# A change to a kernel

A Trainium2 kernel in raw Bass. Each change is traced through the code before it is run; then its result is given, and at the end why.

## The inputs

From the reference program:

~~~python
D_MODEL = 1024
BATCH = 1
SEQ = 1024
DEPTH = 2
GRID_W = 64
CTX_LEN = 256
NORM_EPS = 1e-6
ROPE_BASE = 10000.0
Q_BLOCK = 128
MLA_HEADS = 6
MLA_Q_RANK = 256
MLA_KV_RANK = 128
MLA_NOPE = 64
MLA_ROPE = 32
MLA_V = 64
MLA_WIDTH = MLA_HEADS * MLA_V
MLA_SCALE = (MLA_NOPE + MLA_ROPE) ** -0.5
SWA_HEADS = 6
SWA_KV_HEADS = 2
SWA_REP = SWA_HEADS // SWA_KV_HEADS
SWA_HEAD_DIM = 64
SWA_WINDOW = 128
SWA_WIDTH = SWA_HEADS * SWA_HEAD_DIM
SWA_SCALE = SWA_HEAD_DIM ** -0.5
CONV_CH = 256
CONV_K = 3
MIX_WIDTH = MLA_WIDTH + SWA_WIDTH + CONV_CH
IN_SPLITS = (MLA_Q_RANK, MLA_KV_RANK, MLA_ROPE, SWA_WIDTH, SWA_KV_HEADS * SWA_HEAD_DIM, SWA_KV_HEADS * SWA_HEAD_DIM, CONV_CH, CONV_CH, CONV_CH)
IN_WIDTH = sum(IN_SPLITS)
N_EXPERTS = 16
EXPERT_FF = 512
EC_CAPACITY_FACTOR = 2
N_MOD = 6
DEPTH_2 = 1
CHUNK = 64
PLE_DIM = 256
ROPE_THETA = 10000.0
GLA_HEADS = 4
GLA_WIDTH = D_MODEL // 2
GLA_DK = GLA_WIDTH // 2 // GLA_HEADS
GLA_DV = GLA_WIDTH // GLA_HEADS
GLA_GATE_RANK = 16
def setup_inputs(seed=0):
    out = dict(first_inputs(seed))
    for name, value in second_inputs(seed + 1).items():
        if name != "x":
            out[name + "_2"] = value
    return out
def setup_inputs(seed=0):
    import zlib
    import numpy as np
    out = dict(_drawn_inputs(seed))
    spreads = {}
    factors = {'norm1_g': 4.116,
     'mla_q_norm_g': 8.0,
     'mla_kv_norm_g': 8.0,
     'swa_sink': 8.0,
     'norm2_g': 4.761,
     'b_a_2': 2.957,
     'lam_q2_2': 8.0,
     'lam_k2_2': 8.0,
     'norm_ple_2': 3.056}
    for name, (base, spread) in spreads.items():
        noise = np.random.default_rng([zlib.crc32(name.encode()), seed]).standard_normal(out[name].shape)
        drawn = base * np.exp(spread * noise) if base else spread * noise
        out[name] = __import__('jax').numpy.asarray(drawn.astype(out[name].dtype))
    for name, factor in factors.items():
        out[name] = (out[name] * factor).astype(out[name].dtype)
    return out
~~~

## The kernel

This version passes the check below. Parts that the changes do not touch are left out, as marked.

~~~python
from contextlib import ExitStack, contextmanager
import math
import numpy as np
# ... lines 4 to 9 stand in the diff
ALU = mybir.AluOpType
ACT = mybir.ActivationFunctionType
AX = mybir.AxisListType
P = 128
D = 1024
KD = D // P
NCTX, NLAT = 256, 1024
NT = NCTX + NLAT
TT = NT // P
CT = NCTX // P
EPS = 1e-6
LAYERS = 2
NE, FF = 16, 512
CAP_L, CAP_C = 2 * NLAT // NE, 2 * NCTX // NE
SLOTS = CAP_L + CAP_C
# ... lines 25 to 27 left out
ALL = [(0, NCTX), (NCTX, 512), (NCTX + 512, 512)]
LAT = ALL[1:]
XT0 = 0
HT0 = XT0 + KD * NT
PR0 = HT0 + KD * NT
FREE0 = PR0 + 15 * NT
ARENA = 50000
# ... lines 35 to 39 left out
class Links:
    def __init__(self, eng, sem):
        self.eng, self.sem, self.n, self.base = eng, sem, 0, 0
    def __call__(self, ins):
        self.n += 1
        ins.then_inc(self.sem, 1)
        self.eng.wait_ge(self.sem, self.base + self.n)
class Kernel:
    def __init__(self, nc, ctx, aps, columns):
        self.nc, self.a, self.v = nc, aps, columns
        dram = lambda name, *shape: nc.dram_tensor(name, shape, F32, kind="Internal").ap()
# ... lines 51 to 56 stand in the diff
        self.pools = [[ctx.enter_context(nc.semaphore(f"stage{k}_{i}")) for i in range(44)] for k in range(2)]
        self.swdge = [[ctx.enter_context(nc.semaphore(f"rows{l}_{i}")) for i in range(7)] for l in range(LAYERS)]
        self.turn = 0
        def const(name, shape, dt=F32):
            return ctx.enter_context(nc.sbuf_tensor(name, shape, dt))
        self.ident = const("ident", [P, P])
        self.ones = const("ones", [P, P])
        self.vec = const("vec", [P, aps["vec"].shape[1]])
        self.bmask = const("bmask", [P, 3 * P], BF16)
        self.cond = const("cond", [P, 2 * KD])
        self.cond_e = const("cond_e", [P, 2 * KD])
        self.mods = const("mods", [P, LAYERS * 6 * KD, 2])
        self.dec, self.blast = const("dec", [P, 2 * 16]), const("blast", [P, 2 * 16])
# ... lines 70 to 86 stand in the diff
        mine, before = self.pools[self.turn % 2], self.pools[(self.turn + 1) % 2]
        left = list(mine)
        with nc.Block(no_gpsimd_drain=True) as block:
            if self.turn:
                @block.gpsimd
                def _(pool):
                    pool.sem_clear(range(before[0].num, before[-1].num + 1))
            yield block, (lambda n=1: left.pop(0) if n == 1 else [left.pop(0) for _ in range(n)])
        self.turn += 1
def loop(eng, n, body):
    body(0, True)
    if n > 1:
        with eng.Fori(1, n) as i:
            body(i, False)
def linear(k, M, KT, chunks, w_tile, rhs, evac, engines, wide=P, wring=FREE0, before=None, more=None):
    C = len(chunks)
    ring = k.at(wring, 2, KT * wide)
    with k.stage() as (block, sem):
        loaded, full, free = sem(2), sem(2 * C), sem(2 * C)
        own = {"act": sem(), "dve": sem()}
        pre = sem()
        if more:
            more(block, sem)
# ... lines 110 to 113 left out
            def body(i, first, js=(0, 1)):
                for j in js:
                    if not first:
                        sp.wait_ge(full[j * C + C - 1], i)
                    sp.dma_start(ring[:, j, :], w_tile(2 * i + j)).then_inc(loaded[j], 16)
# ... lines 119 to 133 left out
        def drain(eng, name):
            link = Links(eng, own[name])
            def body(i, first, js=(0, 1)):
                n0 = link.n
# ... lines 138 to 152 left out
            def _(act):
                drain(act, "act")
        if "dve" in engines:
            @block.vector
            def _(dve):
                drain(dve, "dve")
# ... lines 159 to 164 left out
def pick(T, m, t0, n, rows=slice(0, P)):
# ... lines 166 to 168 left out
def tile_of(W, m):
    if isinstance(m, int):
        return W[m]
    return W[sl(m)].rearrange("a p n -> p (a n)")
class Modulation:
    GROUPS, SLOTS, G = 12, 4, 4
    def __init__(self, k, l, sem, at, banks, columns):
        self.k, self.l = k, l
        self.ring = k.at(at, self.SLOTS, KD * 512)
        self.rows = k.at(at + self.SLOTS * KD * 512, 2, 512)
        self.banks, self.columns = banks, columns
        self.loaded, self.made, self.taken, self.turned, self.own = sem(self.SLOTS), sem(), sem(), sem(), sem()
    def groups(self, eng, body, start=0):
        loop(eng, self.GROUPS // self.SLOTS, lambda i, first: [body(i, j, first) for j in range(self.SLOTS)])
    def load(self, sp, which="all"):
        def body(i, j, first):
            if not first:
                sp.wait_ge(self.made, self.SLOTS * i + j - self.SLOTS + 1)
            sp.dma_start(self.ring[:, j, :], tile_of(self.k.a["ada_w"], self.GROUPS * self.l + self.SLOTS * i + j))\
              .then_inc(self.loaded[j], 16)
# ... lines 189 to 217 left out
        def body(i, j, first):
            g = self.SLOTS * i + j
            act.wait_ge(self.made, g + 1)
            if not first or j >= 2:
                act.wait_ge(self.turned, g - 1)
            act.activation(self.rows[0:2, j % 2, :], self.k.bank[self.banks[j % 2]][0:2, :], ACT.Copy).then_inc(self.taken, 1)
# ... lines 224 to 226 left out
        link = Links(dve, self.own)
# ... lines 228 to 255 left out
        def _(pe):
            pe.wait_ge(cond_set, 1)
            pe.wait_ge(ld, 48)
            m.multiply(pe)
        @block.scalar
        def _(act):
            act.wait_ge(ld2, 16)
            act.activation(e[:, :], x[:, :], ACT.Exp, scale=-1.0).then_inc(ex, 1)
            m.take(act)
# ... lines 265 to 275 left out
def to_features(k, src, tiles, t0, out, stage_at, engines=("act", "dve")):
    rows = k.at(stage_at, 2, D)
    srcv = src.rearrange("(t p) n -> t p n", p=P)
    with k.stage() as (block, sem):
        loaded, full, free = sem(2), sem(4), sem(4)
        @block.sync
        def _(sp):
            def body(i, first):
                for j in range(2):
                    if not first:
                        sp.wait_ge(full[2 * j + 1], i)
                    sp.dma_start(rows[:, j, :], tile_of(srcv, 2 * i + j)).then_inc(loaded[j], 16)
            loop(sp, tiles // 2, body)
        @block.tensor
        def _(pe):
            def body(i, first):
                for j in range(2):
                    pe.wait_ge(loaded[j], 16 * i + 16)
                    for q in range(2):
                        b = 2 * j + q
                        if not first:
                            pe.wait_ge(free[b], i)
# ... lines 298 to 300 left out
                        mm.then_inc(full[b], 1)
            loop(pe, tiles // 2, body)
        def drain(eng, qs):
            def body(i, first):
                for j in range(2):
                    for q in qs:
                        b = 2 * j + q
                        eng.wait_ge(full[b], i + 1)
                        out(eng, q, t0 + (2 * i + j) * P, k.bank[b], free[b])
            loop(eng, tiles // 2, body)
        if engines[0] == "act":
            @block.scalar
            def _(act):
                drain(act, (0,))
        @block.vector
        def _(dve):
            drain(dve, (1,) if engines[0] == "act" else (0, 1))
def copy(eng, out, in_):
# ... lines 319 to 385 stand in the diff
def prepare(k, l, with_ctx):
    PR = k.at(PR0, 15, NT)
    MIX = k.at(HT0, KD, NT)
    SV = k.at(SV0, NT // P, P)
# ... lines 390 to 396 left out
    with k.stage() as (block, sem):
        ld, swapped, used, tfull, tfree, own, own2, z, y = [sem() for _ in range(9)]
        @block.sync
        def _(sp):
            for dst, src in ((cos, "swa_cos"), (sin, "swa_sin"), (mcos, "mla_cos"), (msin, "mla_sin"), (swap, "swap32")):
                sp.dma_start(dst, k.a[src]).then_inc(ld, 16)
# ... lines 403 to 415 left out
        def _(act):
            for g in range(3):
                act.wait_ge(tfull, g + 1)
                n = min(4, NT // P - 4 * g)
                act.activation(SV[:, 4 * g:4 * g + n, :], k.bank[g][:, 0:n * P].rearrange("p (a b) -> p a b", b=P), ACT.Copy)
# ... lines 421 to 458 left out
def attention(k, n_it, scale, nk, qcols, kcols, load_q, chunks, v, out, sink=None, at_=TAB0):
    H, B = 6, 12
# ... lines 461 to 469 left out
    cols, wide = [], 0
    for n, _ in chunks:
# ... lines 472 to 489 left out
        def _(pool):
            def body(pool, i, first, last):
                for j in range(2):
                    if not first:
                        pool.wait_ge(s_full, B * (i - 1) + H * j + H)
                    load_q(pool, i, j, q[:, j, :], kk[:, j, :]).then_inc(q_in, 1)
            steps(body)(pool)
# ... lines 497 to 651 left out
    PR, MIX, SV = k.at(PR0, 15, NT), k.at(HT0, KD, NT), k.at(SV0, NT // P, P)
# ... lines 653 to 658 left out
        pe.matmul(to, idb, mask, start=False, stop=True, skip_group_check=True)
# ... lines 660 to 678 left out
    block = lambda i, j: 2 * i + j + 1
# ... lines 680 to 698 left out
def latent_projections(k, l, with_ctx):
    PR = k.at(PR0, 15, NT)
    QT, KT, V = k.at(XT0, 6, NT), k.at(KT0, 6, NT), k.at(V0, NT // P, 384)
    cos, sin = k.at(FREE0 + 512, NLAT), k.at(FREE0 + 512 + NLAT, NLAT)
    tmp = k.at(FREE0 + 512 + 2 * NLAT, 2, 512)
    chunks = ALL if with_ctx else LAT
# ... lines 705 to 727 left out
    with k.stage() as (block, sem):
        ld, full, out_a, out_v = sem(), sem(), sem(), sem()
        @block.sync
        def _(sp):
            sp.dma_start(w, k.a["w_uv"][l]).then_inc(ld, 16)
        @block.tensor
        def _(pe):
            pe.wait_ge(ld, 16)
            for t in range(NT // P):
                if t >= 8:
                    pe.wait_ge(out_a, 1 + (t - 8) // 2) if t % 2 == 0 else pe.wait_ge(out_v, 1)
                pe.matmul(k.bank[t % 8][:, 0:384], PR[:, CKV, t * P:(t + 1) * P], w, start=True, stop=True).then_inc(full, 1)
        def drain(eng, odd, out):
            for h in range(odd, 6, 2):
                copy(eng, KT[64:96, h, :], PR[64:96, KR, :])
            for t in range(odd, NT // P, 2):
                eng.wait_ge(full, t + 1)
                copy(eng, V[:, t, :], k.bank[t % 8][:, 0:384]).then_inc(out, 1)
        @block.scalar
        def _(act):
            drain(act, 0, out_a)
        @block.vector
        def _(dve):
            drain(dve, 1, out_v)
def latent_attention(k, l, with_ctx):
    QT, KT, V, MIX = k.at(XT0, 6, NT), k.at(KT0, 6, NT), k.at(V0, NT // P, 384), k.at(HT0, KD, NT)
    def run(n_it, t0, keys):
# ... lines 755 to 757 left out
        def part(c0, n):
            return n, lambda pe, to, q, kk, h, i, j: pe.matmul(
                to, q[0:96, h * P:(h + 1) * P], KT[0:96, h, c0:c0 + n], start=True, stop=True)
        attention(k, n_it, MLA_SCALE, keys // P, 6 * P, 0, load,
                  [part(c0, min(512, keys - c0)) for c0 in range(0, keys, 512)],
                  lambda t, h, i, j: V[:, t, h * 64:(h + 1) * 64],
                  lambda i, j: MIX[:, 0:3, sl(tok(i, j), P)], at_=FREE0)
    run(NLAT // P // 2, NCTX, NT)
    if with_ctx:
        run(1, 0, NCTX)
def mixed(k, l, with_ctx):
# ... lines 769 to 781 stand in the diff
            eng.wait_ge(pre, 16)
        x = pick(XT, m, t0, n)
        g = gate(m, t0) if gate else None
        if g is None:
# ... lines 786 to 804 stand in the diff
        zeroed, set_ = k.swdge[l][6], sem()
        @block.gpsimd
        def _(pool):
            pool.memset(zeros, 0.0).then_inc(set_, 1)
            pool.wait_ge(set_, 1)
            t = acc.shape[0] // P
# ... lines 811 to 817 stand in the diff
    norm(k, lat, lat, 1, ALL, lambda kt, t0: vcol("kv_norm", l), None, width=128, at_=TAB0)
    cq = PR[:, CQ:CQ + 2, :]
    norm(k, cq, cq, 2, rest, lambda kt, t0: vcol("q_norm", 2 * l + kt), None, width=256, at_=TAB0)
# ... lines 821 to 824 left out
    return gain(1)
# ... lines 826 to 828 left out
def route(k, l, with_ctx):
    HT = k.at(HT0, KD, NT)
# ... lines 831 to 833 left out
    work = k.at(o + 200, NT)
# ... lines 835 to 842 left out
    with k.stage() as (block, sem):
        ld, full, free, sent = sem(), sem(4), sem(4), sem(2)
        m1 = Modulation(k, l + 1, sem, PR0 + 5000, (2, 3), 1) if l + 1 < LAYERS else None
        lg, sub, ex, aff, afft, top, picked, back, own = [sem() for _ in range(9)]
# ... lines 847 to 898 left out
        def _(act):
            out_rows(act, 0)
            act.wait_ge(sub, 1)
            act.activation(sm[:, tiles[0]:, :], sm[:, tiles[0]:, :], ACT.Exp).then_inc(ex, 1)
            if m1:
                m1.take(act)
# ... lines 905 to 941 left out
def experts(k, l, with_ctx):
    ring = k.at(HT0, 2, 12 * 1024)
    o = HT0 + 24 * 1024
    W = SLOTS if with_ctx else CAP_L
# ... lines 946 to 961 left out
    def pairs(eng, body):
        body(0, True, False)
        with eng.Fori(1, N2 - 1) as i:
            body(i, False, False)
        body(N2 - 1, False, True)
    with k.stage() as (block, sem):
        w_gu, w_d, idx_set, aff_set, gate_set = sem(2), sem(2), sem(), sem(), sem()
        gate = k.at(SEL0 + 5 * NE + 4, 9)
# ... lines 970 to 1095 left out
        def _(act):
            take_x(act, 0, 0, GA, x_act)
            def body(i, first, last):
                for j in range(2):
# ... lines 1100 to 1111 left out
                    for h in range(2):
                        act.wait_ge(y_full, YF * e + h + (2 if with_ctx else 1))
                        act.activation(ys[:, j, 512 * h:512 * h + 512], k.bank[5 + h][:, :], ACT.Copy,
                                       scale=aslot[:, j:j + 1]).then_inc(y_act, 1)
# ... lines 1116 to 1136 left out
def combine(k, l, with_ctx):
    XT = k.at(XT0, KD, NT)
    def part(tiles, t0):
        def add(eng, q, tok, bank, free):
# ... lines 1141 to 1143 left out
            ins.then_inc(free, 1)
# ... lines 1145 to 1148 left out
def second_half(k, l, gain):
    with_ctx = l < LAYERS - 1
    XT, HT = k.at(XT0, KD, NT), k.at(HT0, KD, NT)
# ... lines 1152 to 1155 left out
GH, GC = 4, 64
NCH = NLAT // GC
LT = NLAT // P
DH, DSCALE = 4, 64 ** -0.5
LAM_INIT = 0.8 - 0.6 * math.exp(0.0)
FFT = 22
GQ, GK, GA, GV, GG, DQ, DK, DV = 0, 2, 4, 5, 9, 13, 17, 21
NPROJ = 25
END2 = PR0 + NPROJ * NLAT
def latent(v):
    return v[:, :, NCTX:NT]
def project2(k):
# ... lines 1168 to 1178 stand in the diff
    wa, keep, dec = k.at(END2, 256), k.at(END2 + 256, NLAT), k.dec
    with k.stage() as (block, sem):
        ld, zf, zs, ab, ex, ln, own, ebs, kds, kde = [sem() for _ in range(10)]
        q, kk = PR[:, GQ:GQ + 2, :], PR[:, GK:GK + 2, :]
        @block.sync
        def _(sp):
            sp.dma_start(wa[0:16, :], k.a["w_a_up_2"]).then_inc(ld, 16)
            sp.dma_start(keep, k.a["chunk_keep"]).then_inc(ld, 16)
        @block.tensor
        def _(pe):
            pe.wait_ge(ld, 32)
            for f in range(2):
                for c in range(2):
                    pe.matmul(k.bank[2 * f + c][:, :], wa[0:16, f * P:(f + 1) * P], PR[0:16, GA, 512 * c:512 * c + 512],
                              start=True, stop=True).then_inc(zf, 1)
        @block.scalar
        def _(act):
            for f in range(2):
                for c in range(2):
                    act.wait_ge(zf, 2 * f + c + 1)
                    act.activation(b[:, f, 512 * c:512 * c + 512], k.bank[2 * f + c][:, :], ACT.Identity,
                                   bias=k.vec[:, k.v["b_a"] + f:k.v["b_a"] + f + 1]).then_inc(zs, 1)
            act.wait_ge(ab, 1)
            act.activation(eb, eb, ACT.Exp, scale=-1.0).then_inc(ex, 1)
# ... lines 1203 to 1239 left out
def linear_attention(k):
    PR, MIX = k.at(PR0, NPROJ, NLAT), k.at(HT0, KD, NT)
    kd, qb, kb = k.at(XT0, 2, NLAT), k.at(XT0 + 3 * 2048, 2, NLAT), k.at(XT0 + 4 * 2048, 2, NLAT)
    V = k.at(XT0 + 2048, LT, 512)
# ... lines 1244 to 1249 left out
        ld, vt, vt_a, vt_d, s_ready, af, aset, ofull, oout, dsf, own, zer = [sem() for _ in range(12)]
        @block.sync
        def _(sp):
            sp.dma_start(keepf, k.a["fwd_keep"]).then_inc(ld, 16)
            sp.dma_start(keepb, k.a["bwd_keep"]).then_inc(ld, 16)
# ... lines 1255 to 1351 left out
    pos, sn, cs, t1 = (k.at(XT0 + 1024 * n, NLAT) for n in range(4))
# ... lines 1353 to 1361 left out
        ld, own, red, trig, swapped, used, le, ls = [sem() for _ in range(8)]
        @block.sync
        def _(sp):
            sp.dma_start(pos.bitcast(I32), k.a["positions_2"].to_broadcast([P, NLAT])).then_inc(ld, 16)
            sp.dma_start(swap, k.a["swap32"]).then_inc(ld, 16)
            sp.dma_start(inv, k.a["rot_2"]).then_inc(ld, 16)
# ... lines 1368 to 1420 left out
def differential_attention(k):
    PR, MIX = k.at(PR0, NPROJ, NLAT), k.at(HT0, KD, NT)
# ... lines 1423 to 1428 left out
    N = len(units)
    with k.stage() as (block, sem):
        ld, vt, vt_a, s_full, nbs, ps, own, w1, w2, tfull, t_a, t_d, of, oo, fs, rec = [sem() for _ in range(16)]
        @block.sync
        def _(sp):
            sp.dma_start(cmask, k.a["chunk_mask"]).then_inc(ld, 16)
# ... lines 1435 to 1510 left out
        def _(pool):
            for n, (h, i) in enumerate(units):
                p1 = pr[:, n % 2, 1, 0:(i + 1) * P]
                pool.wait_ge(fs, n + 1)
                pool.tensor_scalar(p1, p1, st[:, n % 2, 1, 3:4], None, ALU.mult).then_inc(w1, 1)
        @block.vector
        def _(dve):
# ... lines 1518 to 1526 left out
            for n, (h, i) in enumerate(units):
# ... lines 1528 to 1536 left out
                dve.scalar_tensor_tensor(p0, p0, s0[:, 3:4], p1, ALU.mult, ALU.subtract).then_inc(w2, 1)
# ... lines 1538 to 1543 left out
def gate_linear(k):
    PR, MIX = k.at(PR0, NPROJ, NLAT), k.at(HT0, KD, NT)
    with k.stage() as (block, sem):
        g = sem()
        @block.scalar
        def _(act):
            for h in range(GH):
                act.activation(PR[:, GG + h, :], PR[:, GG + h, :], ACT.Silu).then_inc(g, 1)
        @block.vector
        def _(dve):
            for h in range(GH):
# ... lines 1555 to 1595 stand in the diff
                            act.wait_ge(conv, 2 * i + j - 1)
                        act.activation(U[:, j, 2 + 512 * c:514 + 512 * c], k.bank[2 * j + c][:, :], ACT.Copy)\
# ... lines 1598 to 1614 stand in the diff
                    link(dve.tensor_scalar(y, U[:, j, 2:NLAT + 2], tap(2, m), bias(m), ALU.mult, ALU.add))
                    link(dve.scalar_tensor_tensor(y, U[:, j, 1:NLAT + 1], tap(1, m), y, ALU.mult, ALU.add))
                    dve.scalar_tensor_tensor(y, U[:, j, 0:NLAT], tap(0, m), y, ALU.mult, ALU.add).then_inc(conv, 1)
                dve.wait_ge(gel, i + 1)
                dve.wait_ge(conv, 2 * i + 2)
# ... lines 1620 to 1628 stand in the diff
    project2(k)
    decays(k)
    linear_attention(k)
    rotary2(k)
    differential_attention(k)
    g = MIX[:, 0:GH, :]
    norm(k, g, g, GH, LAT, vcol("gla_norm"), None, at_=XT0, width=P, each=True)
    d = MIX[:, GH:GH + DH, :]
# ... lines 1637 to 1655 stand in the diff
    def evac_p(eng, m, t0, n, bank, link, free, pre):
        g = pick(G, m, t0 - NCTX, n)
        x = pick(XT, m, t0, n)
        link(eng.tensor_tensor(g, bank[:, 0:n], g, ALU.mult))
        eng.tensor_tensor(x, x, g, ALU.add).then_inc(free, 1)
    linear(k, KD, 2, LAT, lambda m: tile_of(k.a["w_ple_proj_2"], m), lambda kt, t0, n: PP[:, kt, t0 - NCTX:t0 - NCTX + n],
           evac_p, ["dve", "dve"], before=load_p)
    norm(k, XT, XT, KD, LAT, vcol("norm_final"), None)
    with k.stage() as (block, sem):
        out = sem()
        @block.sync
        def _(sp):
            sp.dma_start(k.a["out"], latent(XT)).then_inc(out, 16)
            sp.wait_ge(out, 16)
def layouts(i):
    f = lambda n: np.asarray(i[n])
    def tiles(w, cols, wide):
# ... lines 1673 to 1675 left out
        M = w.shape[1] // wide
# ... lines 1677 to 1689 left out
    r["w_in"] = np.stack([tiles(f("w_in")[l], cols, P) for l in range(LAYERS)])
# ... lines 1691 to 1700 left out
    r["w_o"] = np.stack([tiles(f("w_o")[l][rows], None, P) for l in range(LAYERS)])
# ... lines 1702 to 1734 left out
    off, at = {}, 0
    for n, v in vec:
        off[n] = at
# ... lines 1738 to 1751 left out
    r["w_in_2"] = tiles(f("w_in_2")[0], cols, P)
    r["w_out_2"] = tiles(f("w_out_2")[0], None, P)
    up = sum([span(m * P) + span((FFT + m) * P) for m in range(FFT)], [])
    r["w_up_2"] = tiles(f("w_up_2")[0], up, P)
    r["w_down_2"] = tiles(f("w_down_2")[0], None, P)
    r["w_ple_gate_2"] = tiles(f("w_ple_gate_2")[0], None, P)
# ... lines 1758 to 1795 left out
~~~

## The check

Each version is built for the chip and then run in the instruction-level simulator with its race detector on. The run must end, and the outputs must be finite and agree with the reference within bounds. A version can fail by a data race, a semaphore race, a deadlock, NaN or inf, wrong values, a read of memory that it has not written, or a refusal by the build. The simulator fills memory that was never written with NaN and refuses most reads of bytes that still belong to an earlier tile.

## Change 1, to the kernel above

~~~diff
--- before.py
+++ after.py
@@ -4,6 +4,7 @@
 import concourse.bass as bass
 from concourse import mybir
 F32 = mybir.dt.float32
+F32R = mybir.dt.float32r
 BF16 = mybir.dt.bfloat16
 U32 = mybir.dt.uint32
 I32 = mybir.dt.int32
@@ -51,6 +52,7 @@
         self.parked = dram("parked", P, KD, NT)
         self.rows = dram("rows", NT, D)
         self.moe = [dram(f"moe{l}", NT, D) for l in range(LAYERS)]
+        self.arena_at, self.made = (nc.sbuf_base + 31) // 32 * 32, 0
         self.arena = ctx.enter_context(nc.sbuf_tensor("arena", [P, ARENA], F32))
         self.psum = ctx.enter_context(nc.psum_tensor("psum", [P, 8 * 512], F32))
         self.bank = [self.psum[:, 512 * b:512 * (b + 1)] for b in range(8)]
@@ -70,17 +72,20 @@
         self.lam, self.dgain = const("lam", [P, 4]), const("dgain", [P, 4])
         self.negsink = const("negsink", [P, 6 * LAYERS])
         self.gain = const("gain", [P, LAYERS * 2 * KD, 2])
-    def at(self, off, *shape):
-        n = 1
-        for s in shape:
-            n *= s
+    def at(self, off, *shape, dt=F32):
+        n = math.prod(shape)
         assert off + n <= ARENA, (off, shape)
-        v = self.arena[:, off:off + n]
+        self.made += 1
+        head = off % 8
+        v = self.nc.alloc_sbuf_tensor_at(f"at{off}_{self.made}", [P, head + n], dt,
+                                         offset=self.arena_at + 4 * (off - head))[:, head:head + n]
         if len(shape) == 2:
             v = v.rearrange("p (a b) -> p a b", a=shape[0])
         if len(shape) == 3:
             v = v.rearrange("p (a b c) -> p a b c", a=shape[0], b=shape[1])
         return v
+    def part(self, off, *shape):
+        return self.at(off, *shape, dt=F32R)
     @contextmanager
     def stage(self):
         nc = self.nc
@@ -319,67 +324,215 @@
     if "Scalar" in type(eng).__name__:
         return eng.activation(out, in_, ACT.Copy)
     return eng.tensor_copy(out, in_)
-def norm(k, src, dst, KT, chunks, gain, shift, at_=FREE0, park=None, width=D, each=False):
-    sq = k.at(at_, 4, 512)
-    rs = k.at(at_ + 2048, 3, 512)
-    if each:
-        work = [(t0, n, [kt]) for kt in range(KT) for t0, n in chunks]
-    else:
-        work = [(t0, n, list(range(KT))) for t0, n in chunks]
-    upto = [sum(len(kts) for _, _, kts in work[:c]) for c in range(len(work) + 1)]
+class Norm:
+    def __init__(self, k, sem, src, dst, KT, chunks, gain, shift, at_, width=D, each=False, parts=None,
+                 parked=None, banks=range(8)):
+        self.k, self.src, self.dst, self.gain, self.shift, self.width = k, src, dst, gain, shift, width
+        self.parts, self.parked, self.banks = parts, parked, banks
+        self.sq, self.rs = k.at(at_, 4, 512), k.at(at_ + 2048, 3, 512)
+        if each:
+            self.work = [(t0, n, [kt]) for kt in range(KT) for t0, n in chunks]
+        else:
+            self.work = [(t0, n, list(range(KT))) for t0, n in chunks]
+        self.upto = [sum(len(kts) for _, _, kts in self.work[:c]) for c in range(len(self.work) + 1)]
+        self.squared, self.summed, self.own, self.biased, self.rooted, self.scaled = [sem() for _ in range(6)]
+        self.hi_set, self.even_set, self.odd_set, self.shifted = [sem() for _ in range(4)]
+    def act(self, act):
+        sq, rs, src, dst, work, upto = self.sq, self.rs, self.src, self.dst, self.work, self.upto
+        def squares(c, part):
+            if c >= len(work):
+                return
+            t0, n, kts = work[c]
+            for s, kt in list(enumerate(kts, upto[c]))[part]:
+                if s >= 4:
+                    act.wait_ge(self.summed, s - 3)
+                act.activation(sq[:, s % 4, 0:n], src[:, kt, t0:t0 + n], ACT.Square).then_inc(self.squared, 1)
+        def finish(c):
+            t0, n, kts = work[c]
+            for s, kt in enumerate(kts, upto[c]):
+                x = dst[:, kt, t0:t0 + n]
+                if self.parts:
+                    act.wait_ge(self.scaled, s + 1)
+                    out = self.parts[0](kt, t0, n)
+                    act.activation(out, x, ACT.Identity, bias=self.shift(kt, t0) if self.shift else 0.0).then_inc(self.hi_set, 1)
+                elif self.shift:
+                    act.wait_ge(self.scaled, s + 1)
+                    act.activation(x, x, ACT.Identity, bias=self.shift(kt, t0))
+        squares(0, slice(0, None))
+        for c, (t0, n, kts) in enumerate(work):
+            squares(c + 1, slice(0, 2))
+            act.wait_ge(self.biased, c + 1)
+            act.activation(rs[:, c % 3, 0:n], rs[:, c % 3, 0:n], ACT.Sqrt).then_inc(self.rooted, 1)
+            squares(c + 1, slice(2, None))
+            finish(c)
+    def pool(self, pool):
+        for c, (t0, n, kts) in enumerate(self.work if self.parts else []):
+            for s, kt in enumerate(kts, self.upto[c]):
+                if kt % 2:
+                    pool.wait_ge(self.hi_set, s + 1)
+                    x = self.dst[:, kt, t0:t0 + n]
+                    if self.shift:
+                        pool.tensor_scalar(x, x, self.shift(kt, t0), None, ALU.add).then_inc(self.shifted, 1)
+                        pool.wait_ge(self.shifted, s // 2 + 1)
+                    pool.tensor_tensor(self.parts[1](kt, t0, n), x, self.parts[0](kt, t0, n).bitcast(F32),
+                                       ALU.subtract).then_inc(self.odd_set, 1)
+    def sums(self, pe, c):
+        if c < len(self.work):
+            k, (t0, n, kts) = self.k, self.work[c]
+            for s, kt in enumerate(kts, self.upto[c]):
+                pe.wait_ge(self.squared, s + 1)
+                pe.matmul(k.bank[self.banks[c]][:, 0:n], k.ones[:, :], self.sq[:, s % 4, 0:n],
+                          start=(kt == kts[0]), stop=(kt == kts[-1])).then_inc(self.summed, 1)
+    def pe(self, pe):
+        for c in range(len(self.work)):
+            self.sums(pe, c)
+    def dve(self, dve):
+        k, rs, src, dst = self.k, self.rs, self.src, self.dst
+        link = Links(dve, self.own)
+        for c, (t0, n, kts) in enumerate(self.work):
+            dve.wait_ge(self.summed, self.upto[c + 1])
+            dve.tensor_scalar(rs[:, c % 3, 0:n], k.bank[self.banks[c]][:, 0:n], 1.0 / self.width, EPS, ALU.mult, ALU.add)\
+               .then_inc(self.biased, 1)
+            dve.wait_ge(self.rooted, c + 1)
+            link(dve.reciprocal(rs[:, c % 3, 0:n], rs[:, c % 3, 0:n]))
+            if c == 0 and self.parked is not None:
+                dve.wait_ge(self.parked, 16)
+            for kt in kts:
+                dve.scalar_tensor_tensor(dst[:, kt, t0:t0 + n], src[:, kt, t0:t0 + n], self.gain(kt, t0),
+                                         rs[:, c % 3, 0:n], ALU.mult, ALU.mult).then_inc(self.scaled, 1)
+            for s, kt in enumerate(kts if self.parts else [], self.upto[c]):
+                if kt % 2 == 0:
+                    dve.wait_ge(self.hi_set, s + 1)
+                    dve.scalar_tensor_tensor(self.parts[1](kt, t0, n), dst[:, kt, t0:t0 + n],
+                                             self.shift(kt, t0) if self.shift else 0.0,
+                                             self.parts[0](kt, t0, n).bitcast(F32), ALU.add, ALU.subtract).then_inc(self.even_set, 1)
+    def begin(self, pe):
+        self.sums(pe, 0)
+    def ready(self, pe, kt, c):
+        if kt == 0:
+            self.sums(pe, c + 1)
+        pe.wait_ge(self.odd_set if kt % 2 else self.even_set, (self.upto[c] + kt) // 2 + 1)
+class Parts:
+    def __init__(self, k, sem, src, KT, chunks, parts):
+        self.src, self.KT, self.chunks, self.parts = src, KT, chunks, parts
+        self.hi_set, self.even_set, self.odd_set = sem(), sem(), sem()
+    def rest(self, eng, c, kt):
+        t0, n = self.chunks[c]
+        eng.wait_ge(self.hi_set, self.KT * c + kt + 1)
+        eng.tensor_tensor(self.parts[1](kt, t0, n), self.src[:, kt, t0:t0 + n], self.parts[0](kt, t0, n).bitcast(F32),
+                          ALU.subtract).then_inc(self.odd_set if kt % 2 else self.even_set, 1)
+    def ready(self, pe, kt, c):
+        pe.wait_ge(self.odd_set if kt % 2 else self.even_set, (self.KT * c + kt) // 2 + 1)
+    def act(self, act):
+        for c, (t0, n) in enumerate(self.chunks):
+            for kt in range(self.KT):
+                act.activation(self.parts[0](kt, t0, n), self.src[:, kt, t0:t0 + n], ACT.Copy).then_inc(self.hi_set, 1)
+    def pool(self, pool):
+        for c, (t0, n) in enumerate(self.chunks):
+            for kt in range(self.KT):
+                if kt % 2:
+                    self.rest(pool, c, kt)
+    def dve(self, dve):
+        for c, (t0, n) in enumerate(self.chunks):
+            for kt in range(0, self.KT, 2):
+                self.rest(dve, c, kt)
+    def begin(self, pe):
+        pass
+def norm(k, src, dst, KT, chunks, gain, shift, at_=FREE0, width=D, each=False):
     with k.stage() as (block, sem):
-        squared, summed, own, biased, rooted, scaled, parked = [sem() for _ in range(7)]
-        if park is not None:
-            @block.sync
-            def _(sp):
-                sp.dma_start(park, src).then_inc(parked, 16)
-                sp.wait_ge(parked, 16)
+        m = Norm(k, sem, src, dst, KT, chunks, gain, shift, at_, width=width, each=each)
+        block.scalar(m.act)
+        block.tensor(m.pe)
+        block.vector(m.dve)
+def split_linear(k, M, KT, chunks, w_tile, x, evac, engines, wring, make=None, before=None, more=None, whi=None, wide=P):
+    C, W = len(chunks), KT * wide
+    raw, lo = k.at(wring, 2, W), k.part(wring, 2, W)
+    hi = k.part(wring + 2 * W if whi is None else whi, 2, W)
+    N = M // 2
+    def walk(eng, body):
+        odd = M % 2
+        body(0, True, M == 2, (0, 1))
+        if N > 2 - odd:
+            with eng.Fori(1, N - (1 - odd)) as i:
+                body(i, False, False, (0, 1))
+        if odd:
+            body(N, False, True, (0,))
+        elif N > 1:
+            body(N - 1, False, True, (0, 1))
+    with k.stage() as (block, sem):
+        loaded, full, free = sem(2), sem(2 * C), sem(2 * C)
+        w_hi, w_lo, pre = sem(), sem(), sem()
+        own = {"act": sem(), "dve": sem()}
+        m = make(sem) if make else None
+        if more:
+            more(block, sem)
+        if m:
+            block.gpsimd(m.pool)
+        @block.sync
+        def _(sp):
+            def body(i, first, last, js):
+                for j in js:
+                    if not first:
+                        sp.wait_ge(full[j * C + C - 1], i)
+                    sp.dma_start(raw[:, j, :], w_tile(2 * i + j)).then_inc(loaded[j], 16)
+                if first and before:
+                    before(sp, pre)
+            walk(sp, body)
+        @block.tensor
+        def _(pe):
+            if m:
+                m.begin(pe)
+            def body(i, first, last, js):
+                for j in js:
+                    pe.wait_ge(w_lo, 2 * i + j + 1)
+                    for c, (t0, n) in enumerate(chunks):
+                        b = j * C + c
+                        if not first:
+                            pe.wait_ge(free[b], i)
+                        for kt in range(KT):
+                            if m and first and j == 0:
+                                m.ready(pe, kt, c)
+                            w = slice(kt * wide, (kt + 1) * wide)
+                            out = k.bank[b][0:wide, 0:n]
+                            pe.matmul(out, hi[:, j, w], x[0](kt, t0, n), start=(kt == 0), stop=False)
+                            pe.matmul(out, hi[:, j, w], x[1](kt, t0, n), start=False, stop=False)
+                            mm = pe.matmul(out, lo[:, j, w], x[0](kt, t0, n), start=False, stop=(kt == KT - 1))
+                        mm.then_inc(full[b], 1)
+            walk(pe, body)
+        def drain(eng, name, split):
+            link = Links(eng, own[name])
+            split(0, 0)
+            if m:
+                (m.act if name == "act" else m.dve)(eng)
+            def body(i, first, last, js):
+                n0 = link.n
+                if not first:
+                    link.base = i * body.steps - n0
+                for j in js:
+                    if not (last and j == js[-1]):
+                        split(i + j, 1 - j)
+                    for c, (t0, n) in enumerate(chunks):
+                        if engines[c] == name:
+                            b = j * C + c
+                            eng.wait_ge(full[b], i + 1)
+                            evac(eng, 2 * i + j, t0, n, k.bank[b], link, free[b], pre)
+                if first:
+                    body.steps = link.n - n0
+                elif js == (0, 1):
+                    link.n = n0
+            walk(eng, body)
         @block.scalar
         def _(act):
-            def squares(c):
-                t0, n, kts = work[c]
-                for s, kt in enumerate(kts, upto[c]):
-                    if s >= 4:
-                        act.wait_ge(summed, s - 3)
-                    act.activation(sq[:, s % 4, 0:n], src[:, kt, t0:t0 + n], ACT.Square).then_inc(squared, 1)
-            squares(0)
-            for c, (t0, n, kts) in enumerate(work):
-                if c + 1 < len(work):
-                    squares(c + 1)
-                act.wait_ge(biased, c + 1)
-                act.activation(rs[:, c % 3, 0:n], rs[:, c % 3, 0:n], ACT.Sqrt).then_inc(rooted, 1)
-            if shift:
-                for c, (t0, n, kts) in enumerate(work):
-                    for s, kt in enumerate(kts, upto[c]):
-                        act.wait_ge(scaled, s + 1)
-                        act.activation(dst[:, kt, t0:t0 + n], dst[:, kt, t0:t0 + n], ACT.Identity,
-                                       bias=shift(kt, t0))
-        @block.tensor
-        def _(pe):
-            for c, (t0, n, kts) in enumerate(work):
-                for s, kt in enumerate(kts, upto[c]):
-                    pe.wait_ge(squared, s + 1)
-                    pe.matmul(k.bank[c][:, 0:n], k.ones[:, :], sq[:, s % 4, 0:n],
-                              start=(kt == kts[0]), stop=(kt == kts[-1])).then_inc(summed, 1)
+            def split(i, j):
+                act.wait_ge(loaded[j], 16 * i + 16)
+                act.activation(hi[:, j, :], raw[:, j, :], ACT.Copy).then_inc(w_hi, 1)
+            drain(act, "act", split)
         @block.vector
         def _(dve):
-            link = Links(dve, own)
-            def scale(c):
-                t0, n, kts = work[c]
-                dve.wait_ge(rooted, c + 1)
-                link(dve.reciprocal(rs[:, c % 3, 0:n], rs[:, c % 3, 0:n]))
-                for kt in kts:
-                    if park is not None and kt == kts[0] and c == 0:
-                        dve.wait_ge(parked, 16)
-                    dve.scalar_tensor_tensor(dst[:, kt, t0:t0 + n], src[:, kt, t0:t0 + n], gain(kt, t0),
-                                             rs[:, c % 3, 0:n], ALU.mult, ALU.mult).then_inc(scaled, 1)
-            for c, (t0, n, kts) in enumerate(work):
-                dve.wait_ge(summed, upto[c + 1])
-                dve.tensor_scalar(rs[:, c % 3, 0:n], k.bank[c][:, 0:n], 1.0 / width, EPS, ALU.mult, ALU.add)\
-                   .then_inc(biased, 1)
-                if c:
-                    scale(c - 1)
-            scale(len(work) - 1)
+            def split(i, j):
+                dve.wait_ge(w_hi, 2 * i + j + 1)
+                dve.tensor_tensor(lo[:, j, :], raw[:, j, :], hi[:, j, :].bitcast(F32), ALU.subtract).then_inc(w_lo, 1)
+            drain(dve, "dve", split)
 CKV, KR, SK, SVT, CQ, SQ, CB, CC, CU = 0, 1, 2, 3, 4, 6, 9, 11, 13
 SV0 = FREE0
 TAB0 = SV0 + NT
@@ -769,13 +922,15 @@
     XT, MIX = k.at(XT0, KD, NT), k.at(HT0, KD, NT)
     def parked(sp, pre):
         sp.dma_start(XT, k.parked).then_inc(pre, 16)
-    residual(k, KD, KD, ALL if with_ctx else LAT, lambda m: tile_of(k.a["w_o"][l], m),
-             lambda kt, t0, n: MIX[:, kt, t0:t0 + n], lambda m, t0: mod(k, l, 2, m, t0), parked)
+    chunks = ALL if with_ctx else LAT
+    parts = token_parts(k, PR0, HT0)
+    residual(k, KD, KD, chunks, lambda m: tile_of(k.a["w_o"][l], m), parts, lambda m, t0: mod(k, l, 2, m, t0), parked,
+             make=lambda sem: Parts(k, sem, MIX, KD, chunks, parts))
 def mod(k, l, part, m, t0):
     s = 1 if t0 < NCTX else 0
     col = l * 6 * KD + part * KD + m
     return k.mods[:, col, s:s + 1] if isinstance(col, int) else flat(k.mods[:, sl(col), s:s + 1])
-def residual(k, M, KT, chunks, w_tile, rhs, gate, before=None, wring=FREE0):
+def residual(k, M, KT, chunks, w_tile, rhs, gate, before=None, wring=FREE0, make=None):
     XT = k.at(XT0, KD, NT)
     def evac(eng, m, t0, n, bank, link, free, pre):
         if before and isinstance(m, int) and m == 0:
@@ -786,19 +941,36 @@
             eng.tensor_tensor(x, bank[:, 0:n], x, ALU.add).then_inc(free, 1)
         else:
             eng.scalar_tensor_tensor(x, bank[:, 0:n], g, x, ALU.mult, ALU.add).then_inc(free, 1)
-    linear(k, M, KT, chunks, w_tile, rhs, evac, ["dve"] * len(chunks), before=before, wring=wring)
+    if make:
+        split_linear(k, M, KT, chunks, w_tile, rhs, evac, ["dve"] * len(chunks), wring, make=make, before=before)
+    else:
+        linear(k, M, KT, chunks, w_tile, rhs, evac, ["dve"] * len(chunks), before=before, wring=wring)
+def token_parts(k, hi, lo, stride=NT, t1=0):
+    h, l = k.part(hi, KD, stride), k.part(lo, KD, NT)
+    return (lambda kt, t0, n: h[:, kt, t0 - t1:t0 - t1 + n]), (lambda kt, t0, n: l[:, kt, t0:t0 + n])
+def norm_and_park(k, parts, XT, chunks, gain, shift, at_, banks):
+    made = {}
+    def make(sem):
+        made["parked"] = sem()
+        made["norm"] = Norm(k, sem, XT, XT, KD, chunks, gain, shift, at_, parts=parts, parked=made["parked"], banks=banks)
+        return made["norm"]
+    def park(sp, pre):
+        t0 = chunks[0][0]
+        sp.dma_start(k.parked[:, :, t0:NT], XT[:, :, t0:NT]).then_inc(made["parked"], 16)
+        sp.wait_ge(made["parked"], 16)
+    return dict(make=make, before=park)
 def first_half(k, l):
     with_ctx = l < LAYERS - 1
     XT, HT, PR = k.at(XT0, KD, NT), k.at(HT0, KD, NT), k.at(PR0, 15, NT)
     gain = lambda which: lambda kt, t0: k.gain[:, (2 * l + which) * KD + kt, (1 if t0 < NCTX else 0):(2 if t0 < NCTX else 1)]
-    norm(k, XT, HT, KD, ALL, gain(0), lambda kt, t0: mod(k, l, 0, kt, t0), park=k.parked)
+    parts = token_parts(k, HT0, XT0)
     rest = ALL if with_ctx else LAT
     def evac(m0):
         def put(eng, m, t0, n, bank, link, free, pre):
             copy(eng, pick(PR, m0 + m, t0, n), bank[:, 0:n]).then_inc(free, 1)
         return put
-    rhs = lambda kt, t0, n: HT[:, kt, t0:t0 + n]
-    linear(k, 4, KD, ALL, lambda m: tile_of(k.a["w_in"][l], m), rhs, evac(0), ["dve", "act", "dve"])
+    split_linear(k, 4, KD, ALL, lambda m: tile_of(k.a["w_in"][l], m), parts, evac(0), ["dve", "act", "dve"], FREE0,
+                 **norm_and_park(k, parts, XT, ALL, gain(0), lambda kt, t0: mod(k, l, 0, kt, t0), FREE0 + 4 * D, (5, 6, 7)))
     acc = k.moe[l] if with_ctx else k.moe[l][NCTX:NT, :]
     zeros = k.at(SEL0 - D, D)
     def clear_sums(block, sem):
@@ -811,7 +983,8 @@
             pool.dma_start(acc.rearrange("(t p) n -> p t n", p=P),
                            zeros.rearrange("p (a n) -> p a n", a=1).to_broadcast([P, t, D])).then_inc(zeroed, 16)
             pool.wait_ge(zeroed, 16)
-    linear(k, 11, KD, rest, lambda m: tile_of(k.a["w_in"][l], m + 4), rhs, evac(4), ["dve", "act", "dve"], more=clear_sums)
+    split_linear(k, 11, KD, rest, lambda m: tile_of(k.a["w_in"][l], m + 4), parts, evac(4), ["dve", "act", "dve"], FREE0,
+                 more=clear_sums)
     prepare(k, l, with_ctx)
     vcol = lambda name, c: k.vec[:, k.v[name] + c:k.v[name] + c + 1]
     lat = PR[:, CKV:CKV + 1, :]
@@ -1168,11 +1341,11 @@
     XT, HT, PR = k.at(XT0, KD, NT), k.at(HT0, KD, NT), k.at(PR0, NPROJ, NLAT)
     vcol = lambda name: lambda kt, t0: k.vec[:, k.v[name] + kt:k.v[name] + kt + 1]
     norm(k, XT, XT, KD, LAT, vcol("final_g"), None)
-    norm(k, XT, HT, KD, LAT, vcol("norm_mix"), None, park=k.parked)
+    parts = token_parts(k, HT0, XT0, stride=NLAT, t1=NCTX)
     def evac(eng, m, t0, n, bank, link, free, pre):
         copy(eng, pick(PR, m, t0 - NCTX, n), bank[:, 0:n]).then_inc(free, 1)
-    linear(k, NPROJ, KD, LAT, lambda m: tile_of(k.a["w_in_2"], m), lambda kt, t0, n: HT[:, kt, t0:t0 + n],
-           evac, ["act", "dve"], wring=END2)
+    split_linear(k, NPROJ, KD, LAT, lambda m: tile_of(k.a["w_in_2"], m), parts, evac, ["act", "dve"], END2, whi=HT0 + KD * NLAT,
+                 **norm_and_park(k, parts, XT, LAT, vcol("norm_mix"), None, PR0, (6, 7)))
 def decays(k):
     PR = k.at(PR0, NPROJ, NLAT)
     b, eb, enb, qb, kb = (k.at(XT0 + 2048 * n, 2, NLAT) for n in range(5))
@@ -1555,41 +1728,66 @@
                 dve.wait_ge(g, h + 1)
                 o = MIX[:, h, NCTX:NT]
                 dve.tensor_tensor(o, o, PR[:, GG + h, :], ALU.mult)
-def feed_up(k):
-    HT, H = k.at(HT0, KD, NT), k.at(PR0, FFT, NLAT)
+def feed_up(k, gain):
+    XT, H = k.at(XT0, KD, NT), k.at(PR0, FFT, NLAT)
+    x = token_parts(k, HT0, XT0, stride=NLAT, t1=NCTX)
     o = PR0 + FFT * NLAT
     U, Y = k.at(o, 2, NLAT + 2), k.at(o + 2 * (NLAT + 2), 2, NLAT)
-    ring = k.at(o + 4 * NLAT + 4, 2, KD * P)
+    raw, lo = k.at(o + 4 * NLAT + 8, 2, KD * P), k.part(o + 4 * NLAT + 8, 2, KD * P)
+    hi = k.part(HT0 + KD * NLAT, 2, KD * P)
     tap = lambda n, m: k.vec[:, sl(k.v["conv_w_2"] + 2 * FFT * n + m)]
     bias = lambda m: k.vec[:, sl(k.v["conv_b_2"] + m)]
+    def pairs(eng, body):
+        body(0, True, False)
+        with eng.Fori(1, FFT - 1) as i:
+            body(i, False, False)
+        body(FFT - 1, False, True)
     with k.stage() as (block, sem):
         loaded, full, free, conv, gel, own = sem(2), sem(4), sem(4), sem(), sem(), sem()
+        w_hi, w_lo, parked = sem(), sem(), sem()
+        m_ = Norm(k, sem, XT, XT, KD, LAT, gain, None, PR0, parts=x, parked=parked, banks=(6, 7))
+        block.gpsimd(m_.pool)
         @block.sync
         def _(sp):
-            def body(i, first):
+            def body(i, first, last):
                 for j in range(2):
                     if not first:
                         sp.wait_ge(full[2 * j + 1], i)
-                    sp.dma_start(ring[:, j, :], tile_of(k.a["w_up_2"], 2 * i + j)).then_inc(loaded[j], 16)
-            loop(sp, FFT, body)
+                    sp.dma_start(raw[:, j, :], tile_of(k.a["w_up_2"], 2 * i + j)).then_inc(loaded[j], 16)
+                if first:
+                    sp.dma_start(k.parked[:, :, NCTX:NT], XT[:, :, NCTX:NT]).then_inc(parked, 16)
+                    sp.wait_ge(parked, 16)
+            pairs(sp, body)
         @block.tensor
         def _(pe):
-            def body(i, first):
+            m_.begin(pe)
+            def body(i, first, last):
                 for j in range(2):
-                    pe.wait_ge(loaded[j], 16 * i + 16)
+                    pe.wait_ge(w_lo, 2 * i + j + 1)
                     for c, (t0, n) in enumerate(LAT):
                         b = 2 * j + c
                         if not first:
                             pe.wait_ge(free[b], i)
                         for kt in range(KD):
-                            mm = pe.matmul(k.bank[b][:, :], ring[:, j, kt * P:(kt + 1) * P], HT[:, kt, t0:t0 + n],
-                                           start=(kt == 0), stop=(kt == KD - 1))
+                            if first and j == 0:
+                                m_.ready(pe, kt, c)
+                            w = slice(kt * P, (kt + 1) * P)
+                            pe.matmul(k.bank[b][:, :], hi[:, j, w], x[0](kt, t0, n), start=(kt == 0), stop=False)
+                            pe.matmul(k.bank[b][:, :], hi[:, j, w], x[1](kt, t0, n), start=False, stop=False)
+                            mm = pe.matmul(k.bank[b][:, :], lo[:, j, w], x[0](kt, t0, n), start=False, stop=(kt == KD - 1))
                         mm.then_inc(full[b], 1)
-            loop(pe, FFT, body)
+            pairs(pe, body)
         @block.scalar
         def _(act):
-            def body(i, first):
+            def split(i, j):
+                act.wait_ge(loaded[j], 16 * i + 16)
+                act.activation(hi[:, j, :], raw[:, j, :], ACT.Copy).then_inc(w_hi, 1)
+            split(0, 0)
+            m_.act(act)
+            def body(i, first, last):
                 for j in range(2):
+                    if not (last and j):
+                        split(i + j, 1 - j)
                     for c in range(2):
                         act.wait_ge(full[2 * j + c], i + 1)
                         if c == 0 and not first:
@@ -1598,17 +1796,24 @@
                            .then_inc(free[2 * j + c], 1)
                 act.wait_ge(conv, 2 * i + 1)
                 act.activation(Y[:, 0, :], Y[:, 0, :], ACT.Gelu_apprx_tanh).then_inc(gel, 1)
-            loop(act, FFT, body)
+            pairs(act, body)
         @block.vector
         def _(dve):
             link = Links(dve, own)
+            def split(i, j):
+                dve.wait_ge(w_hi, 2 * i + j + 1)
+                dve.tensor_tensor(lo[:, j, :], raw[:, j, :], hi[:, j, :].bitcast(F32), ALU.subtract).then_inc(w_lo, 1)
+            split(0, 0)
+            m_.dve(dve)
             link(dve.memset(U[:, :, 0:2], 0.0))
             lead = link.n
-            def body(i, first):
+            def body(i, first, last):
                 n0 = link.n
                 link.base = 0 if first else i * body.steps + lead - n0
                 for j in range(2):
                     m = 2 * i + j
+                    if not (last and j):
+                        split(i + j, 1 - j)
                     dve.wait_ge(free[2 * j], i + 1)
                     dve.wait_ge(free[2 * j + 1], i + 1)
                     y = Y[:, j, :]
@@ -1620,9 +1825,9 @@
                 link(dve.tensor_tensor(pick(H, i, 0, NLAT), Y[:, 0, :], Y[:, 1, :], ALU.mult))
                 if first:
                     body.steps = link.n - n0
-                else:
+                elif not last:
                     link.n = n0
-            loop(dve, FFT, body)
+            pairs(dve, body)
 def second_block(k):
     XT, HT, PR, MIX = k.at(XT0, KD, NT), k.at(HT0, KD, NT), k.at(PR0, NPROJ, NLAT), k.at(HT0, KD, NT)
     vcol = lambda name: lambda kt, t0: k.vec[:, k.v[name] + kt:k.v[name] + kt + 1]
@@ -1637,19 +1842,22 @@
     norm(k, d, d, DH, LAT, lambda kt, t0: k.dgain[:, kt:kt + 1], None, at_=XT0, width=P, each=True)
     gate_linear(k)
     def parked(sp, pre):
-        sp.dma_start(XT, k.parked).then_inc(pre, 16)
+        sp.dma_start(XT[:, :, NCTX:NT], k.parked[:, :, NCTX:NT]).then_inc(pre, 16)
     hrhs = lambda kt, t0, n: HT[:, kt, t0:t0 + n]
-    residual(k, KD, KD, LAT, lambda m: tile_of(k.a["w_out_2"], m), hrhs, None, parked)
-    norm(k, XT, HT, KD, LAT, vcol("norm_ffn"), None)
-    feed_up(k)
+    parts = token_parts(k, PR0, HT0)
+    residual(k, KD, KD, LAT, lambda m: tile_of(k.a["w_out_2"], m), parts, None, parked,
+             make=lambda sem: Parts(k, sem, MIX, KD, LAT, parts))
+    feed_up(k, vcol("norm_ffn"))
     H = k.at(PR0, FFT, NLAT)
     residual(k, KD, FFT, LAT, lambda m: tile_of(k.a["w_down_2"], m), lambda kt, t0, n: H[:, kt, t0 - NCTX:t0 - NCTX + n],
-             None, wring=PR0 + FFT * NLAT)
-    norm(k, XT, HT, KD, LAT, vcol("norm_ple"), None)
+             None, parked, wring=PR0 + FFT * NLAT)
     G, PP = k.at(PR0, KD, NLAT), k.at(PR0 + KD * NLAT, 2, NLAT)
+    parts = token_parts(k, HT0, PR0 + 10 * NLAT)
+    lo_place = k.at(PR0 + 10 * NLAT, KD, NT)
     def evac_gate(eng, m, t0, n, bank, link, free, pre):
         eng.activation(pick(G, m, t0 - NCTX, n), bank[:, 0:n], ACT.Sigmoid).then_inc(free, 1)
-    linear(k, KD, KD, LAT, lambda m: tile_of(k.a["w_ple_gate_2"], m), hrhs, evac_gate, ["act", "act"])
+    split_linear(k, KD, KD, LAT, lambda m: tile_of(k.a["w_ple_gate_2"], m), parts, evac_gate, ["act", "act"], FREE0 + 2048,
+                 make=lambda sem: Norm(k, sem, XT, lo_place, KD, LAT, vcol("norm_ple"), None, PR0, parts=parts, banks=(6, 7)))
     def load_p(sp, pre):
         sp.dma_start(PP, k.a["p_2"]).then_inc(pre, 16)
         sp.wait_ge(pre, 16)
~~~

### Trace

1. Hunks in order.
- `F32R` alias.
- `arena_at`: `sbuf_base` rounded up to 32 bytes, taken before `arena`.
- `at` makes a new named tensor per call at `arena_at + 4*(off-head)`; `part` is the F32R form.
- `Norm`, `Parts`, `norm`, `split_linear`: hi/lo split of weights (`raw`/`lo` share bytes, `hi` apart) and tokens; semaphores `w_hi`, `w_lo`, `hi_set`, `even_set`, `odd_set`, `shifted`.
- `mixed`, `residual`: `Parts`, hi at PR0, lo over MIX.
- `token_parts`, `norm_and_park`: park DMA on SP.
- `first_half`: M=4 with Norm (banks 5, 6, 7), then M=11.
- `project2`: M=25, `whi=HT0+KD*NLAT`, Norm banks 6, 7, scratch at PR0.
- `feed_up`: Norm inside, split weights.
- `second_block`: latent-only reload, `parked` for the down projection, gate with `lo_place`.

2. Constants and semaphores. NT=1280, HT0=10240, PR0=20480, FREE0=39680, END2=46080. First `split_linear`: 2+6+6+3+2=19, plus `parked` 1, Norm 10: 30 of 44.

3. Space. `first_half`: raw 39680..41728, hi ..43776, Norm scratch 43776..47360. `project2`: raw 46080..48128; token hi 10240..18432, `whi` 18432..20480. `feed_up`: o=43008, U ..45060, Y ..47108, raw 47112..49160. Gate: lo 30720..40960, raw 41728..43776, hi ..45824. All under 50000. SEL0, hence `zeros`, is left out.

4. Bank 5 in `first_half`. b=j*3+c, so bank 5 is both Norm chunk 0 and (j=1,c=2). PE's write at j=1 follows `m.ready` for every chunk at j=0; `even_set` comes on DVE after it has waited on `rooted`, which follows `biased`, the read of bank 5. Ordered.

5. Deadlock in Norm? ACT, KD=8: `squares(0)` s=0..7, s≥4 waits `summed` s-3; PE `begin` supplies 1..8. `squares(1, 0:2)`: s=8, 9 need 5, 6. Sqrt needs `biased` 1, DVE needs `summed` 8. `squares(1, 2:)`: s=10..15 need 7..12. PE `ready(0, 0)` runs `sums(1)` before waiting on `even_set`, after `w_lo` 1, which DVE's `split(0,0)` issues ahead of `m.dve`. So 12 is reached and `finish(0)` runs. At c=1, s=16..23 need 13..20; `sums(2)` comes at `ready(0, 1)` after chunk 0's matmuls, whose lo parts depend on `finish(0)` only. No cycle.

6. In-place scale against squares. DVE scales chunk c after `summed` ≥ upto[c+1], so squares have finished reading. The park DMA gates c==0 with 16. `parked` has one DMA.

7. Pool counts. `shifted` s//2+1: s=1→1, 3→2, 9→5. `ready` kt=1,c=1: (8+1)//2+1=5, the fifth odd. Pool overwrites x after `hi_set` s+1, so ACT's read is done. With `shift` None, pool does only the subtract.

8. Weight split order, M=4 (N=2): `walk` gives body(0), body(1,last). `split(i+j, 1-j)`: i=0: split(0,1), split(1,0); i=1: split(1,1), last skipped. `w_hi` waits 2, 3, 4. Does ACT overwrite `hi[:,0]` while PE reads it? split(1,0) waits `loaded[0]` 32, whose DMA waited `full[2]` ≥1, the last matmul of tile 0. Closed through SP. Can ACT stall? split(1,0) precedes the evac of tile 1; tile 1's matmuls on the first trip wait on no `free`. Later trips: PE tile 2 needs `free[0..2]` 1, evacuated before split(1,0) is issued. Clear.

9. Semaphore race on `w_hi`/`w_lo`: one incrementing engine each. `loaded[j]`: one DMA in flight per slot, since the next waits on `full`.

10. Odd M=11 (N=5): body(0), Fori(1,5), body(5,last,(0,)). At i=4,j=1: split(5,0), `loaded[0]` 96, six loads. At i=5, j=0 is `js[-1]`: skipped. M=25 follows the same pattern. With LAT, M=11's `engines[c]` uses "dve","act". M=8: Fori(1,3), body(3,last). Layer 1's M=11 reads parts for LAT, written for ALL.

11. Scratch at PR0 under outputs. `project2`: sq, rs 20480..24064 is PR tiles 0..3. First evac writes PR[0], chunk 0 (20480..20992, `sq[0]`) on ACT after `full[0]`. `sq[0]` was last read by `sums(1)` at s=12, which precedes those matmuls on PE; the Trainium skill ("PSUM — Partial Sum Buffer") says matmuls complete in program order. `rs` is at 22528+, tile 2, written after `full` i=1, which follows `even_set` of chunk 1. Did DVE's reads of `rs` finish? `even_set` follows `hi_set`, which follows `scaled`. Closed. The gate stage (G at PR0) has the same chain. `feed_up` writes H[0] on DVE after `free`, itself after `full`.

12. `Parts` in `mixed`: hi PR0..30720, lo over MIX. `rest` waits `hi_set`; reads and writes the same bytes in place. The XT reload gates evac at m==0 by `pre` 16. In layer 1 and the second block `parked` context columns were written in layer 0 and 1 (`t0=0`, ALL). After `feed_up` destroys XT, the down residual reloads it through `parked`; `linear`'s call of `before` and the lines of its drain are left out. m=1 evac follows m=0 on DVE after that wait.

13. `feed_up` links. `m_.dve` uses its own `own`. Last trip is a Python int i=21: base=21*steps+lead-n0, n0=lead+steps, so the waits are 21*steps+lead+1.., matching. The last link no longer resets, harmlessly. DVE split(i+1,0) at j=1 needs ACT's split, which needs `full[1]` i+1 via SP; ACT's `conv` wait 2i+j-1 comes after its split. ACT's `conv` 2i+1 wait is met by DVE's j=0 conv, issued before DVE's split(i+1,0). No cycle.

14. DVE `rs` hazards. `tensor_scalar` writes `rs[c%3]`; three chunks or fewer never reuse a slot, but `each=True` with GH=4, LAT gives 8 items. Old code: `scale(c-1)` came after `tensor_scalar(c)`; write c against the read by c-3 had `link` waits of c-2 between on the same semaphore chain. New code: `tensor_scalar(3)` writes `rs[0]`, read by the scale of c=0, which increments only `scaled`; nothing waits on `scaled` without shift or parts. Between them DVE waits `rooted` and `link` for c=1, 2, completions of later DVE instructions on a strict FIFO queue. The distance grew from the old order (one link between) to two links. No new exposure.

15. Shift case of plain `norm`: `finish(c)` waits `scaled` s+1, DVE needs only `rooted`, issued earlier. `squares(c+1, 2:)` are served by `m.pe`.

16. Operand legality. F32R outputs on ACT, DVE and GpSimd; F32R matmul operands. All F32R matmul operands are written by compute instructions under F32R names, never by DMA: `raw` is F32, consistent with the Trainium skill ("DMA: Bandwidth & Descriptors") that a float32r destination is a cast. Whether ACT, DVE or GpSimd may write float32r, the Trainium skill does not say. Pool touches SBUF only. Bytes: raw 47112 is a multiple of 8, head 0. Aliasing: every `at` is now a new name over arena bytes, so each stage reads bytes written under another name; `lo` over `raw`, and `x` over lo parts, alternate names within a stage. The bytes are written before each read (steps 7, 8, 12); how ownership is tracked for fixed-offset tensors is not printed.

17. Numerics. hi·hi + hi·lo + lo·hi drops only lo·lo. Odd: (x+shift)−hi; even: the same in one op. If the hi copy were unrounded, lo=0.

18. Forecast. No printed line yields a race, cycle or wrong index. The riskiest new access is the evac into PR0 over Norm's scratch, closed by `eng.wait_ge(full[b], i + 1)` behind `m.ready`. Open risks, in order: the build's handling of float32r writes and overlapping tensors, then ownership of aliased bytes. A pass is expected.

Verdict before the run: it passes the check (chance of passing: 66 in 100).

### Result

The version read memory that it had not written, or went out of bounds.

~~~text
RuntimeError: Attempt to read data for sbuf tensor at0_4_450 (id: 23) accessed memory that's potentially conflicting with
  - at0_3_107 (line 80, 
~~~

## Trying a fix

The simulator refused a read through `at0_4_450`: `off` 0, `self.made` 4. The bytes belong to `at0_3_107`, also `off` 0, made one call earlier at line 80, the `alloc_sbuf_tensor_at` line. The change turned each `at` call into a new tensor, while stages hand data over by calling `k.at` again: `first_half`, `mixed` and `combine` each make their own `XT`. Step 16 saw the aliasing but treated written bytes as enough. Here they were likely last written under the other name. Every buffer that stages hand over by calling `k.at` again needs one shared owner; making F32 views slices of `arena` again gives it one. A cache by shape would miss differently shaped views. F32R parts can keep their own tensors: each pair of token parts is created once and passed on, and weight parts are made and used within a stage.

~~~diff
--- before.py
+++ after.py
@@ -78,6 +78,9 @@
         self.made += 1
         head = off % 8
-        v = self.nc.alloc_sbuf_tensor_at(f"at{off}_{self.made}", [P, head + n], dt,
-                                         offset=self.arena_at + 4 * (off - head))[:, head:head + n]
+        if dt == F32:
+            v = self.arena[:, off:off + n]
+        else:
+            v = self.nc.alloc_sbuf_tensor_at(f"at{off}_{self.made}", [P, head + n], dt,
+                                             offset=self.arena_at + 4 * (off - head))[:, head:head + n]
         if len(shape) == 2:
             v = v.rearrange("p (a b) -> p a b", a=shape[0])
~~~

All F32 stages again share `arena`, so renewed `XT`, `PR` and `MIX` views have one owner. Within a split, `raw` or `x` is read before `lo` replaces its bytes, and a DMA, an evacuation or another F32 write rewrites them before an F32 read. The overlay adds no space. Remaining risks are a left-out whole-width read of bytes last written as F32R, an `arena_at` that differs from the arena's real base, and a hidden race or bound. A pass is likelier than not. Chance of passing: 66 in 100.

The patched version was refused by the build.

~~~text
DOES NOT COMPILE: (TensorTensor: I-460)Source Kernel "kernel:"File "kernel.py",line 380 [INTERNAL_ERROR] [NCC_IBIR228] State buffer allocation failed: total size of tensors that need to be allocated in state buffer to execute I-460 exceeds state buffer per-partition capacity.
Total accessed bytes per partition: 281928
Tensor details:
arena: 200000 Bytes per Partition and total of: 25600000 Bytes in SB
at10240_7_447: 40960 Bytes per Partition and total of: 5242880 Bytes in SB
at0_8_448: 40960 Bytes per Partition and total of: 5242880 Bytes in SB
SB partition size: 229376
[cut]
~~~

### A second try, on top of the first

The run stopped in the build, so it does not test the first cause; the first patch fell short by making its instructions too large. I-460, at line 380, is the `tensor_tensor` in `Norm.pool`. The build adds the whole size of each tensor an instruction names, overlapping or not: `arena` 200000, `at10240_7_447` (token hi) 40960 and `at0_8_448` (token lo) 40960, 281920 of the reported 281928, against 229376. Next to `arena`, 29376 bytes remain. The weight subtraction names two parts of 2 * 1024 * 4 = 8192, 216384 in all, and fits. The token subtractions in `Norm` and `Parts` do not. Each needs one `kt`, so `token_parts` must make one tensor per `kt`: at most 1280 * 4 = 5120 bytes, 210240 with both. Changing it there mends all five users.

~~~diff
--- before.py
+++ after.py
@@ -950,6 +950,7 @@
         linear(k, M, KT, chunks, w_tile, rhs, evac, ["dve"] * len(chunks), before=before, wring=wring)
 def token_parts(k, hi, lo, stride=NT, t1=0):
-    h, l = k.part(hi, KD, stride), k.part(lo, KD, NT)
-    return (lambda kt, t0, n: h[:, kt, t0 - t1:t0 - t1 + n]), (lambda kt, t0, n: l[:, kt, t0:t0 + n])
+    h = [k.part(hi + kt * stride, stride) for kt in range(KD)]
+    l = [k.part(lo + kt * NT, NT) for kt in range(KD)]
+    return (lambda kt, t0, n: h[kt][:, t0 - t1:t0 - t1 + n]), (lambda kt, t0, n: l[kt][:, t0:t0 + n])
 def norm_and_park(k, parts, XT, chunks, gain, shift, at_, banks):
     made = {}
~~~

The addresses and order of all accesses stay as they were; only the tensors' extents shrink. Token subtractions fall to about 210240 bytes plus a small scalar tensor such as `mods` (768), and weight ones stay at 216384, so the limit holds. Every `kt` is a Python int, so list indexing works, and every start is a multiple of 8 words. The ownership cure is still unrun, and a later race, a stale owner or another build rule may show. Chance of passing: 66 in 100.

The patched version passed the check.

The pass confirms that F32 views on `arena` end the ownership refusal and that one part per `kt` meets the size limit; the patched version was not run on a chip. By the code it issues the same instructions and waits at the same addresses, provided that `arena` starts at `arena_at`, which the printed lines do not show, so only the check is quieted. It gives up no overlap and no part of the split. No run tested the second hunk alone.

## Why change 1 failed

The deciding rule comes from the check's description: most reads of bytes that still belong to an earlier tile are refused. The passing kernel was protected by `v = self.arena[:, off:off + n]`, one tensor under every view.

The build's rule, shown by its refusal, is that the tensors one instruction names are added at full size, overlaps included.

Both versions address the same words. The repair changes no address, instruction or wait, so by the code only the checker objects to this read (not run on a chip).

The trace in hindsight. Step 16 reached the place and let it go: "every `at` is now a new name over arena bytes, so each stage reads bytes written under another name", closed with "how ownership is tracked for fixed-offset tensors is not printed". The rule was printed with the check. Its support, "steps 7, 8, 12", concerns ordering and the hi/lo parts, not ownership of F32 views carried between stages.

The printed code showed the pattern on every schedule. `first_half` makes a fresh `XT`, and `Norm` reads it as `src` before any write under that name. `mixed` makes a fresh `MIX` that `Parts.act` reads first. Step 18 ranked ownership last among its open risks and still expected a pass. The semaphore count of step 2 (30) and the offsets of step 3 recount correctly. The patched version leaves those offsets as they are.

To carry over. When a helper that sliced one arena tensor is changed to allocate a new tensor per call at a fixed offset, take each buffer carried from one stage to the next, and each pair of names that overlap within a stage, and check that every read goes through the tensor under which its bytes were last written. If a fresh name is read first, the simulator refuses most such reads even though the bytes are right. Where a repair mixes the arena with tensors laid over it, also add up the full sizes of all tensors that one instruction names.
